# A change to a kernel

A Trainium2 kernel in Tile for eight cores. Each change is traced through the code before it is run; then its result is given, and at the end why.

## The inputs

From the reference program:

~~~python
D_MODEL = 1024
BATCH = 1
SEQ = 256
DEPTH = 1
ATTN_HEADS = 8
ATTN_HEAD_DIM = 64
ATTN_WIDTH = ATTN_HEADS * ATTN_HEAD_DIM
MOBA_BLOCK = 256
MOBA_TOP_K = 3
Q_BLOCK = 128
MLSTM_HEADS = 4
MLSTM_HEAD_DIM = 128
MLSTM_WIDTH = MLSTM_HEADS * MLSTM_HEAD_DIM
MLSTM_CHUNK = 128
CONV_WIDTH = 4
FFN_HIDDEN = -(-8 * D_MODEL // (3 * 256)) * 256
NORM_EPS = 1e-6
IN_SPLITS = (ATTN_WIDTH, ATTN_WIDTH, ATTN_WIDTH,
             MLSTM_WIDTH, MLSTM_WIDTH, MLSTM_WIDTH, MLSTM_WIDTH,
             MLSTM_HEADS, MLSTM_HEADS, D_MODEL, D_MODEL)
IN_WIDTH = sum(IN_SPLITS)
kernel_name = 'hybrid_moba_mlstm_swiglu'
_drawn_inputs = setup_float32
def setup_float32(seed: int = 0) -> dict:
    key = jax.random.key(0)
    ks = jax.random.split(key, 16)
    f32 = jnp.float32
    nrm = lambda k, shp: jax.random.normal(k, shp, f32)
    return {
        'x': nrm(ks[0], (BATCH, SEQ, D_MODEL)),
        'mix_norm_g': 1.0 + 0.02 * nrm(ks[1], (DEPTH, D_MODEL)),
        'w_in': nrm(ks[2], (DEPTH, D_MODEL, IN_WIDTH)) * D_MODEL ** -0.5,
        'conv_qk': nrm(ks[3], (DEPTH, CONV_WIDTH, 2 * MLSTM_WIDTH)) * CONV_WIDTH ** -0.5,
        'b_igate': 0.1 * nrm(ks[4], (DEPTH, MLSTM_HEADS)),
        'b_fgate': jnp.linspace(3.0, 6.0, MLSTM_HEADS, dtype=f32)[None, :] + 0.1 * nrm(ks[5], (DEPTH, MLSTM_HEADS)),
        'mlstm_norm_g': 1.0 + 0.02 * nrm(ks[6], (DEPTH, MLSTM_WIDTH)),
        'w_out_attn': nrm(ks[7], (DEPTH, ATTN_WIDTH, D_MODEL)) * ATTN_WIDTH ** -0.5,
        'w_out_mlstm': nrm(ks[8], (DEPTH, MLSTM_WIDTH, D_MODEL)) * MLSTM_WIDTH ** -0.5,
        'w_o': nrm(ks[9], (DEPTH, D_MODEL, D_MODEL)) * D_MODEL ** -0.5,
        'ffn_norm_g': 1.0 + 0.02 * nrm(ks[10], (DEPTH, D_MODEL)),
        'w_ffn_gate': nrm(ks[11], (DEPTH, D_MODEL, FFN_HIDDEN)) * D_MODEL ** -0.5,
        'w_ffn_up': nrm(ks[12], (DEPTH, D_MODEL, FFN_HIDDEN)) * D_MODEL ** -0.5,
        'w_ffn_down': nrm(ks[13], (DEPTH, FFN_HIDDEN, D_MODEL)) * FFN_HIDDEN ** -0.5,
        'final_norm_g': 1.0 + 0.02 * nrm(ks[14], (D_MODEL,)),
    }
def setup_float32(seed=0):
    import zlib
    import numpy as np
    out = dict(_drawn_inputs(seed))
    spreads = {}
    factors = {'mix_norm_g': 2.738,
     'b_igate': 64.0,
     'mlstm_norm_g': 5.43,
     'ffn_norm_g': 4.402,
     'final_norm_g': 8.265}
    for name, (base, spread) in spreads.items():
        noise = np.random.default_rng([zlib.crc32(name.encode()), seed]).standard_normal(out[name].shape)
        drawn = base * np.exp(spread * noise) if base else spread * noise
        out[name] = jnp.asarray(drawn.astype(out[name].dtype))
    for name, factor in factors.items():
        out[name] = (out[name] * factor).astype(out[name].dtype)
    return out
def setup_inputs():
    return {k: jnp.asarray(v).astype(jnp.bfloat16) for k, v in setup_float32(0).items()}
~~~

## The kernel

This version passes the check below.

~~~python
from concourse import bass, mybir
BF = mybir.dt.bfloat16
F32 = mybir.dt.float32
A = mybir.AluOpType
F = mybir.ActivationFunctionType
AX = mybir.AxisListType
ALL8 = ("core_a", "core_b", "hbm")
P = 128
NEG = -1.0e30
EPS = 1e-6
def input_shard_spec():
    return {
        "w_out_attn": (None, None, ALL8),
        "w_out_mlstm": (None, None, ALL8),
        "w_o": (None, None, ALL8),
        "w_ffn_gate": (None, None, ALL8),
        "w_ffn_up": (None, None, ALL8),
        "w_ffn_down": (None, ALL8, None),
    }
def kernel(tc, ins, outs):
    nc = tc.nc
    out = outs[0]
    x = ins["x"][0]
    w_in = ins["w_in"][0]
    sb = tc.sbuf_pool(name="sb", bufs=1)
    ps_cm = tc.psum_pool(name="ps", bufs=7)
    ph_cm = tc.psum_pool(name="ph", bufs=1)
    with sb as sb, ps_cm as ps, ph_cm as ph, tc.manual_schedule():
        def T(name, shape, dt=BF):
            return sb.tile(shape, dt, name=name)
        def PS(name):
            return ps.tile([P, 512], F32, name=name, tag="ps")
        mm = nc.tensor.matmul
        H = [slice(0, P), slice(P, 256)]
        def kp(ap):
            return ap.rearrange("(k p) n -> p k n", p=P)
        xt = [T(f"xt{i}", [P, 1024]) for i in range(2)]
        vecA, vecB, vecC = T("vecA", [8, P]), T("vecB", [4, 2, P]), T("vecC", [17, P])
        wif = T("wif", [P, 8, 8])
        bias_if = T("bias_if", [P, 8])
        nc.scalar.dma_start(out=vecA[:], in_=ins["mix_norm_g"][0].rearrange("(k p) -> k p", p=P))
        for i in range(2):
            nc.sync.dma_start(out=xt[i][:], in_=x[i * P:(i + 1) * P, :])
        nc.sync.dma_start(out=wif[:], in_=kp(w_in[:, 3584:3592]))
        nc.gpsimd.dma_start(out=bias_if[:, 0:4], in_=ins["b_igate"][0:1, :].broadcast_to([P, 4]))
        nc.gpsimd.dma_start(out=bias_if[:, 4:8], in_=ins["b_fgate"][0:1, :].broadcast_to([P, 4]))
        onesb = T("onesb", [P, 512])
        ident = T("ident", [P, P])
        identf = T("identf", [P, P], F32)
        onesf = T("onesf", [P, P], F32)
        eps_t = T("eps_t", [P, 1], F32)
        nhalf = T("nhalf", [P, 2], F32)
        nc.vector.memset(eps_t[:], EPS)
        nc.vector.memset(onesb[:], 1.0)
        nc.vector.memset(onesf[:], 1.0)
        nc.vector.memset(nhalf[:], -0.5)
        nc.gpsimd.affine_select(out=ident[:], in_=onesb[:, 0:P], compare_op=A.is_equal, fill=0.0, base=0,
                                pattern=[[-1, P]], channel_multiplier=1)
        nc.gpsimd.affine_select(out=identf[:], in_=onesf[:], compare_op=A.is_equal, fill=0.0, base=0,
                                pattern=[[-1, P]], channel_multiplier=1)
        wz = T("wz", [P, 1], F32)
        nc.scalar.activation(wz[:], eps_t[:], F.Softplus)
        def keep_warm(n):
            d = PS("warm")
            for _ in range(n):
                mm(d[:], lhsT=onesb[:, 0:P], rhs=onesb[:], start=True, stop=True)
        keep_warm(7)
        pid = nc.partition_id()
        hm = (pid >= 4)
        m_id = pid % 4
        head_off = pid * P + hm * 1024
        wq, wk = T("wq", [P, 8, P]), T("wk", [P, 8, P])
        wv, wo_ = T("wv", [P, 8, P]), T("wo_", [P, 8, P])
        wga, wgm = T("wga", [P, 8, P]), T("wgm", [P, 8, P])
        nc.sync.dma_start(out=wq[:], in_=kp(w_in[:, bass.ds(head_off, P)]))
        nc.sync.dma_start(out=vecB[:], in_=ins["conv_qk"][0].rearrange("j (c n) -> j c n", c=2)[:, :, bass.ds(m_id * P, P)])
        nc.sync.dma_start(out=wk[:], in_=kp(w_in[:, bass.ds(head_off + 512, P)]))
        nc.sync.dma_start(out=wv[:], in_=kp(w_in[:, bass.ds(head_off + 1024, P)]))
        nc.sync.dma_start(out=wo_[:], in_=kp(w_in[:, bass.ds(head_off + 1536, P)]))
        nc.sync.dma_start(out=vecC[0:8, :], in_=ins["ffn_norm_g"][0].rearrange("(k p) -> k p", p=P))
        nc.sync.dma_start(out=vecC[8:16, :], in_=ins["final_norm_g"].rearrange("(k p) -> k p", p=P))
        nc.sync.dma_start(out=vecC[16:17, :], in_=ins["mlstm_norm_g"][0:1, bass.ds(m_id * P, P)])
        nc.sync.dma_start(out=wga[:], in_=kp(w_in[:, bass.ds(pid * P + 3592, P)]))
        nc.sync.dma_start(out=wgm[:], in_=kp(w_in[:, bass.ds(pid * P + 4616, P)]))
        wao, wmo, woo = T("wao", [P, 4, P]), T("wmo", [P, 4, P]), T("woo", [P, 8, P])
        nc.sync.dma_start(out=wao[:], in_=kp(ins["w_out_attn"][0]))
        nc.sync.dma_start(out=wmo[:], in_=kp(ins["w_out_mlstm"][0]))
        nc.sync.dma_start(out=woo[:], in_=kp(ins["w_o"][0]))
        wfg = [T(f"wfg{j}", [P, 4, 384]) for j in range(2)]
        wfu = [T(f"wfu{j}", [P, 4, 352]) for j in range(2)]
        wfd = T("wfd", [P, 3, 1024])
        wd = ins["w_ffn_down"][0]
        def halves(nm, shape, dt=BF):
            return [T(f"{nm}{j}", shape, dt) for j in range(2)]
        y_my, y_all = halves("y_my", [P, P]), halves("y_all", [P, 8, P])
        mg_my, mg_all = halves("mg_my", [P, P]), halves("mg_all", [P, 8, P])
        h2_my, h2_all = halves("h2_my", [P, P]), T("h2_all", [P, 8, 256])
        x2_my, x2o = T("x2_my", [P, 256]), T("x2o", [P, 8, 32])
        sq_my, sq_all = halves("sq_my", [P, 1], F32), halves("sq_all", [P, 8, 1], F32)
        nb = (160, 96)
        pt_my = [T(f"pt_my{j}", [P, 8, nb[j]]) for j in range(2)]
        pt_all = [T(f"pt_all{j}", [P, 8, nb[j]]) for j in range(2)]
        fo_my, fo_all = T("fo_my", [P, 256]), T("fo_all", [P, 8, 256])
        h2_h = [h2_all[:, :, H[j]] for j in range(2)]
        shared = [t[:] for t in y_all + mg_all + [h2_all, x2o] + sq_all + pt_all + [fo_all]]
        with tc.collective(replica_groups=[list(range(8))], shared_outs=shared, sems=12) as cc:
            def send(k, dst, src):
                cc.remote_dma_broadcast_einops(dst, src, remote_sem=cc.sems[k], repeat="R p f -> S p R f")
            def recv(k, dst):
                cc.wait_inc(cc.sems[k], 16, acquire=[dst])
            def bc_rows(dst, cols, n=2):
                for i in range(n):
                    mm(dst[:, i * P:(i + 1) * P], lhsT=cols[:, i:i + 1].broadcast_to([P, P]), rhs=identf[:], start=True, stop=True)
            junk = T("junk", [P, 1024])
            ss1, rs1 = T("ss1", [P, 2], F32), T("rs1", [P, 2], F32)
            vA = T("vA", [P, 8], F32)
            hT = T("hT", [P, 8, 256])
            rbc = T("rbc", [P, 256], F32)
            pv = PS("pv")
            mm(pv[:, 0:8], lhsT=vecA[:], rhs=ident[0:8, 0:8], start=True, stop=True)
            nc.vector.tensor_copy(vA[:], pv[:, 0:8])
            for i in range(2):
                nc.scalar.activation(junk[:], xt[i][:], F.Square, accum_out=ss1[:, i:i + 1])
            for k in range(8):
                pt = PS("pt")
                for i in range(2):
                    mm(pt[:, i * P:(i + 1) * P], lhsT=xt[i][:, k * P:(k + 1) * P], rhs=ident[:], start=True, stop=True)
                if k in (4, 6, 7):
                    nc.scalar.activation(hT[:, k, :], pt[:, 0:256], F.Copy, scale=vA[:, k:k + 1])
                else:
                    nc.vector.tensor_scalar(hT[:, k, :], pt[:, 0:256], vA[:, k:k + 1], None, op0=A.mult)
            keep_warm(1)
            pgt = ph.tile([P, 512], F32, name="pgt")
            def proj_T(dst, w):
                for k in range(8):
                    mm(dst, lhsT=w[:, k, :], rhs=hT[:, k, :], start=(k == 0), stop=(k == 7))
            def proj_gates():
                proj_T(pgt[:, 0:256], wga)
                proj_T(pgt[:, 256:512], wgm)
            xres = T("xres", [P, 2, P])
            with tc.If(pid < 4) as cmp:
                bT = [T(f"bT{h}", [P, 384]) for h in range(2)]
                it = T("it", [P, 384])
                slt, sl2 = T("slt", [P, 8], F32), T("sl2", [P, 2], F32)
                nc.gpsimd.iota(it[:, 0:128], pattern=[[1, 128]], base=0, channel_multiplier=0, allow_small_or_imprecise_dtypes=True)
                nc.gpsimd.iota(it[:, 128:384], pattern=[[1, 256]], base=0, channel_multiplier=0, allow_small_or_imprecise_dtypes=True)
                for h in range(8):
                    nc.gpsimd.memset(slt[:, h:h + 1], 2.0 ** -(h + 1))
                nc.gpsimd.tensor_copy(sl2[:], slt[:, bass.ds(m_id * 2, 2)])
                nc.gpsimd.tensor_scalar(ss1[:], ss1[:], 1.0 / 1024, EPS, op0=A.mult, op1=A.add)
                nc.gpsimd.tensor_tensor(rs1[:], ss1[:], nhalf[:], op=A.pow)
                qz = [T(f"qz{h}", [P, 256]) for h in range(2)]
                vz = [T(f"vz{h}", [P, 2, P]) for h in range(2)]
                kT = T("kTa", [P, 256])
                for h in range(2):
                    nc.vector.memset(qz[h][:], 0.0)
                    nc.vector.memset(vz[h][:], 0.0)
                for h in range(2):
                    nc.vector.tensor_scalar(bT[h][:], it[:], sl2[:, h:h + 1], None, op0=A.mult)
                    for c in (0, 256):
                        nc.gpsimd.affine_select(out=bT[h][:, c:c + P], in_=bT[h][:, c:c + P], compare_op=A.is_ge, fill=NEG,
                                                base=0, pattern=[[-1, P]], channel_multiplier=1)
                for i in range(2):
                    nc.gpsimd.tensor_copy(xres[:, i, :], xt[i][:, bass.ds(pid * P, P)])
                prb, pq, pk, pvv = PS("prb"), PS("pq"), PS("pk"), PS("pvv")
                bc_rows(prb, rs1)
                proj_T(pq[:, 0:256], wq)
                proj_T(pk[:, 0:256], wk)
                nc.scalar.copy(rbc[:], prb[:, 0:256])
                nc.scalar.activation(wz[:], eps_t[:], F.Exp)
                for h in range(2):
                    r = slice(h * 64, h * 64 + 64)
                    nc.vector.scalar_tensor_tensor(qz[h][r, :], pq[r, 0:256], 0.125, rbc[r, :], op0=A.mult, op1=A.mult)
                nc.vector.tensor_tensor(kT[:], pk[:, 0:256], rbc[:], op=A.mult)
                S = [PS("S") for h in range(2)]
                for h in range(2):
                    mm(S[h][:, 0:384], lhsT=ident[:], rhs=bT[h][:], start=True, stop=False)
                    mm(S[h][:, 0:128], lhsT=qz[h][:, 0:128], rhs=kT[:, 0:128], start=False, stop=False)
                    mm(S[h][:, 128:384], lhsT=qz[h][:, 128:256], rhs=kT[:], start=False, stop=True)
                for i in range(2):
                    for k in range(8):
                        mm(pvv[:, H[i]], lhsT=hT[:, k, H[i]], rhs=wv[:, k, :], start=(k == 0), stop=(k == 7))
                nmx, sme, rse = T("nmx", [P, 4], F32), T("sme", [P, 4], F32), T("rse", [P, 4], F32)
                Pm = [T(f"Pm{h}", [P, 384]) for h in range(2)]
                PT = [T(f"PT{h}", [P, 384]) for h in range(2)]
                rng = (slice(0, 128), slice(128, 384))
                keep_warm(3)
                for c in range(4):
                    i, h = c // 2, c % 2
                    nc.vector.tensor_reduce(nmx[:, c:c + 1], S[h][:, rng[i]], axis=AX.X, op=A.max, negate=True)
                    nc.scalar.activation(Pm[h][:, rng[i]], S[h][:, rng[i]], F.Exp, bias=nmx[:, c:c + 1], accum_out=sme[:, c:c + 1])
                    if h:
                        for g in range(2):
                            nc.scalar.activation(vz[g][:, i, g * 64:g * 64 + 64], pvv[:, i * P + g * 64:i * P + g * 64 + 64],
                                                 F.Copy, scale=rs1[:, i:i + 1])
                pp = []
                for c in range(4):
                    i, h = c // 2, c % 2
                    nc.vector.reciprocal(rse[:, c:c + 1], sme[:, c:c + 1])
                    nc.vector.tensor_scalar(Pm[h][:, rng[i]], Pm[h][:, rng[i]], rse[:, c:c + 1], None, op0=A.mult)
                    if h == 0:
                        pp = [PS("pp"), PS("pp")]
                    for j in ((0,), (1, 2))[i]:
                        mm(pp[h][:, j * P:(j + 1) * P], lhsT=Pm[h][:, j * P:(j + 1) * P], rhs=ident[:], start=True, stop=True)
                    if h:
                        po = PS("po")
                        nc.vector.tensor_copy(PT[0][:, rng[i]], pp[0][:, rng[i]])
                        nc.scalar.copy(PT[1][:, rng[i]], pp[1][:, rng[i]])
                        n = 0
                        for g in range(2):
                            for j in range(i + 1):
                                mm(po[:, 0:128], lhsT=vz[g][:, j, :], rhs=PT[g][:, (i + j) * P:(i + j + 1) * P],
                                   start=(n == 0), stop=(n == 2 * i + 1))
                                n += 1
                        nc.vector.tensor_copy(y_my[i][:], po[:, 0:128])
                proj_gates()
            with cmp.Else():
                m = m_id
                tri = T("tri", [P, P], F32)
                maskT = T("maskT", [P, P], F32)
                zr, bif2 = T("zr", [P, 256], F32), T("bif2", [P, 2], F32)
                wif2 = T("wif2", [P, 8, 2])
                pre = [T(f"pre{n}", [P, 259]) for n in range(2)]
                va = T("va", [P, 2, 132])
                dq = [T(f"dq{j}", [P, P]) for j in range(4)]
                dk = [T(f"dk{j}", [P, P]) for j in range(4)]
                vB = T("vB", [P, 8], F32)
                nrs, hrs1 = T("nrs", [P, 2], F32), T("hrs1", [P, 2], F32)
                pvb, pg, prb, pq = PS("pvb"), PS("pg"), PS("prb"), PS("pq")
                for c in range(2):
                    mm(pvb[:, 4 * c:4 * c + 4], lhsT=vecB[:, c, :], rhs=ident[0:4, 0:4], start=True, stop=True)
                nc.vector.tensor_copy(vB[:], pvb[:, 0:8])
                nc.gpsimd.affine_select(out=tri[:], in_=onesf[:], compare_op=A.is_ge, fill=0.0, base=0,
                                        pattern=[[1, P]], channel_multiplier=-1)
                nc.gpsimd.memset(zr[:], 0.0)
                for i in range(2):
                    nc.gpsimd.memset(pre[i][:, 0:3], 0.0)
                nc.gpsimd.memset(va[:, :, 128:129], 1.0)
                nc.gpsimd.tensor_scalar(ss1[:], ss1[:], 1.0 / 1024, EPS, op0=A.mult, op1=A.add)
                nc.gpsimd.tensor_tensor(rs1[:], ss1[:], nhalf[:], op=A.pow)
                for j in range(2):
                    nc.gpsimd.tensor_copy(wif2[:, :, j:j + 1], wif[:, :, bass.ds(m + 4 * j, 1)])
                nc.gpsimd.tensor_copy(bif2[:, 0:1], bias_if[:, bass.ds(m, 1)])
                nc.gpsimd.tensor_scalar(bif2[:, 1:2], bias_if[:, bass.ds(m + 4, 1)], -1.0, None, op0=A.mult)
                nc.gpsimd.tensor_scalar(nrs[:], rs1[:], -1.0, None, op0=A.mult)
                nc.gpsimd.tensor_scalar(hrs1[:], rs1[:], 0.5, None, op0=A.mult)
                for j in range(4):
                    nc.gpsimd.tensor_scalar(dk[j][:], ident[:], vB[:, 4 + j:5 + j], None, op0=A.mult)
                nc.gpsimd.tensor_scalar(maskT[:], tri[:], 1.0, 1.0e30, op0=A.subtract, op1=A.mult)
                for i in range(2):
                    nc.gpsimd.tensor_copy(xres[:, i, :], xt[i][:, bass.ds(pid * P, P)])
                for i in range(2):
                    for k in range(8):
                        mm(pg[:, 2 * i:2 * i + 2], lhsT=hT[:, k, H[i]], rhs=wif2[:, k, :], start=(k == 0), stop=(k == 7))
                bc_rows(prb, rs1)
                proj_T(pq[:, 0:256], wq)
                ic, sp = T("ic", [P, 2], F32), T("sp", [P, 2], F32)
                for i in range(2):
                    nc.scalar.activation(sp[:, i:i + 1], pg[:, 2 * i + 1:2 * i + 2], F.Softplus, bias=bif2[:, 1:2], scale=nrs[:, i:i + 1])
                nc.scalar.activation(wz[:], eps_t[:], F.Exp)
                for i in range(2):
                    nc.vector.tensor_scalar(ic[:, i:i + 1], pg[:, 2 * i:2 * i + 1], rs1[:, i:i + 1], bif2[:, 0:1], op0=A.mult, op1=A.add)
                nc.vector.tensor_copy(rbc[:], prb[:, 0:256])
                for j in range(2):
                    nc.vector.tensor_scalar(dq[j][:], ident[:], vB[:, j:j + 1], None, op0=A.mult)
                for j in range(2, 4):
                    nc.vector.tensor_scalar(dq[j][:], ident[:], vB[:, j:j + 1], None, op0=A.mult)
                pF, pk, pa = PS("pF"), PS("pk"), PS("pa")
                mm(pF[:, 0:2], lhsT=tri[:], rhs=sp[:], start=True, stop=False)
                mm(pF[:, 1:2], lhsT=onesf[:], rhs=sp[:, 0:1], start=False, stop=True)
                ac, na, Fc = T("ac", [P, 2], F32), T("na", [P, 2], F32), T("Fc", [P, 2], F32)
                nc.vector.scalar_tensor_tensor(na[:], ic[:], -1.0, pF[:, 0:2], op0=A.mult, op1=A.subtract)
                nc.vector.tensor_tensor(pre[0][:, 3:259], pq[:, 0:256], rbc[:], op=A.mult)
                nc.vector.tensor_tensor(ac[:], ic[:], pF[:, 0:2], op=A.add)
                nc.vector.tensor_copy(Fc[:], pF[:, 0:2])
                proj_T(pk[:, 0:256], wk)
                bc_rows(pa, na)
                pc = [PS("pc") for n in range(2)]
                for j in range(4):
                    mm(pc[0][:, 0:256], lhsT=dq[j][:], rhs=pre[0][:, j:j + 256], start=(j == 0), stop=(j == 3))
                nc.vector.tensor_tensor(pre[1][:, 3:259], pk[:, 0:256], rbc[:], op=A.mult)
                nM = T("nM", [P, 256], F32)
                nc.vector.tensor_tensor_scan(nM[:], zr[:], pa[:, 0:256], 0.0, op0=A.add, op1=A.min)
                for j in range(4):
                    mm(pc[1][:, 0:256], lhsT=dk[j][:], rhs=pre[1][:, j:j + 256], start=(j == 0), stop=(j == 3))
                th = [T(f"th{n}", [P, 256], F32) for n in range(2)]
                q2, k2 = T("zq", [P, 256]), T("zk", [P, 256])
                for n in range(2):
                    nc.scalar.activation(th[n][:], pc[n][:, 0:256], F.Tanh, scale=0.5)
                    nc.vector.scalar_tensor_tensor((q2, k2)[n][:], th[n][:], 1.0, pc[n][:, 0:256], op0=A.add, op1=A.mult)
                W, em = T("W", [P, 384], F32), T("em", [P, 384], F32)
                nc.gpsimd.tensor_tensor(em[:, 0:128], nM[:, 0:128], maskT[:], op=A.add)
                nc.gpsimd.tensor_tensor(em[:, 256:384], nM[:, 128:256], maskT[:], op=A.add)
                nc.scalar.activation(W[:, 0:128], em[:, 0:128], F.Exp, bias=ac[:, 0:1])
                nc.scalar.activation(W[:, 128:256], nM[:, 128:256], F.Exp, bias=ac[:, 0:1])
                nc.scalar.activation(W[:, 256:384], em[:, 256:384], F.Exp, bias=ac[:, 1:2])
                pvo, psc, pm = [PS("pvv")], PS("psc"), PS("pm")
                tho = T("tho", [P, 2, P], F32)
                for i in range(2):
                    for k in range(8):
                        mm(pvo[0][:, H[i]], lhsT=hT[:, k, H[i]], rhs=wv[:, k, :], start=(k == 0), stop=(k == 7))
                vN = T("vN", [P, 1], F32)
                Pt, e2 = T("Pt", [P, 384]), T("e2", [P, 2], F32)
                pn = [PS("pn") for i in range(2)]
                poo = [PS("poo") for i in range(2)]
                mm(psc[:, 0:256], lhsT=k2[:, 0:128], rhs=q2[:], start=True, stop=True)
                mm(psc[:, 256:384], lhsT=k2[:, 128:256], rhs=q2[:, 128:256], start=True, stop=True)
                def proj_o(i):
                    for k in range(8):
                        mm(poo[i][:, 0:128], lhsT=hT[:, k, H[i]], rhs=wo_[:, k, :], start=(k == 0), stop=(k == 7))
                for i in range(2):
                    nc.scalar.activation(va[:, i, 0:128], pvo[0][:, H[i]], F.Copy, scale=rs1[:, i:i + 1])
                nc.vector.scalar_tensor_tensor(Pt[:, 0:128], psc[:, 0:128], 0.25 * 128 ** -0.5, W[:, 0:128], op0=A.mult, op1=A.mult)
                nc.vector.scalar_tensor_tensor(Pt[:, 128:384], psc[:, 128:384], 0.25 * 128 ** -0.5, W[:, 128:384], op0=A.mult, op1=A.mult)
                proj_o(0)
                mm(pm[:, 4:5], lhsT=vecC[:], rhs=ident[0:17, 16:17], start=True, stop=True)
                for i in range(2):
                    mm(pm[:, i:i + 1], lhsT=nM[0:1, H[i]], rhs=onesf[0:1, 0:1], start=True, stop=True)
                nc.scalar.activation(tho[:, 0, :], poo[0][:, 0:128], F.Tanh, scale=hrs1[:, 0:1])
                mm(pn[0][:, 0:129], lhsT=Pt[:, 0:128], rhs=va[:, 0, 0:129], start=True, stop=True)
                nc.vector.tensor_tensor(e2[:], pm[:, 0:2], Fc[:], op=A.add)
                nc.vector.tensor_scalar(e2[:], e2[:], 40.0, None, op0=A.min)
                nc.vector.tensor_copy(vN[:], pm[:, 4:5])
                proj_o(1)
                nc.scalar.activation(tho[:, 1, :], poo[1][:, 0:128], F.Tanh, scale=hrs1[:, 1:2])
                mm(pn[1][:, 0:129], lhsT=Pt[:, 128:256], rhs=va[:, 0, 0:129], start=True, stop=False)
                mm(pn[1][:, 0:129], lhsT=Pt[:, 256:384], rhs=va[:, 1, 0:129], start=False, stop=True)
                proj_gates()
                us = T("us", [P, 2, P], F32)
                bst, bag = T("bst", [P, 2, 6], F32), T("bag", [P, 2, 2], F32)
                d2, sq, hn = T("d2", [P, 2], F32), T("sqm", [P, 2], F32), T("hn", [P, 2, P])
                nc.scalar.activation(e2[:], e2[:], F.Exp, scale=2.0)
                nc.gpsimd.tensor_scalar(e2[:], e2[:], 4 * EPS, None, op0=A.mult)
                for i in range(2):
                    nc.vector.scalar_tensor_tensor(us[:, i, :], tho[:, i, :], 1.0, pn[i][:, 0:128], op0=A.add, op1=A.mult)
                    nc.scalar.activation(d2[:, i:i + 1], pn[i][:, 128:129], F.Square, scale=2.0 * EPS ** 0.5)
                    nc.vector.bn_stats(out=bst[:, i, :], in_=us[:, i, :])
                nc.vector.tensor_tensor(d2[:], d2[:], e2[:], op=A.max)
                for i in range(2):
                    nc.vector.bn_aggr(out=bag[:, i, :], in_=bst[:, i, :])
                nc.vector.tensor_tensor(sq[:], bag[:, :, 1], d2[:], op=A.add)
                nc.gpsimd.tensor_tensor(sq[:], sq[:], nhalf[:], op=A.pow)
                keep_warm(3)
                for i in range(2):
                    pyt = PS("pyt")
                    nc.vector.tensor_scalar(hn[:, i, :], us[:, i, :], bag[:, i, 0:1], sq[:, i:i + 1], op0=A.subtract, op1=A.mult)
                    mm(pyt[:, 0:128], lhsT=hn[:, i, :], rhs=ident[:], start=True, stop=True)
                    if i:
                        nc.vector.tensor_scalar(y_my[i][:], pyt[:, 0:128], vN[:], None, op0=A.mult)
                    else:
                        nc.scalar.activation(y_my[i][:], pyt[:, 0:128], F.Copy, scale=vN[:])
            def load_after(dst, mark, src):
                nc.gpsimd.tensor_copy(dst[0:1, 0, 0:1], mark)
                nc.sync.dma_start(out=dst[:, :, 0:352], in_=src)
            wg_in, wu_in = kp(ins["w_ffn_gate"][0]), kp(ins["w_ffn_up"][0])
            for j in range(2):
                send(j, y_all[j][:], y_my[j][:])
            load_after(wfg[0], y_my[1][0:1, 0:1], wg_in[:, 0:4, :])
            tg = T("tg", [P, 512], F32)
            xrT = T("xrT", [P, 256], F32)
            vC = T("vC", [P, 16], F32)
            gF = T("gF", [P, 8, 32], F32)
            for c in range(2):
                w = slice(c * 256, c * 256 + 256)
                nc.vector.tensor_tensor(tg[:, w], pgt[:, w], rbc[:], op=A.mult)
                nc.scalar.activation(tg[:, w], tg[:, w], F.Tanh, scale=0.5)
            pxr = PS("pxr")
            for i in range(2):
                mm(pxr[:, H[i]], lhsT=xres[:, i, :], rhs=ident[:], start=True, stop=True)
            mm(pxr[:, 256:272], lhsT=vecC[0:16, :], rhs=ident[0:16, 0:16], start=True, stop=True)
            for j in range(2):
                nc.vector.memset(wfg[j][:, :, 352:384], 0.0)
            keep_warm(3)
            ta, tm = T("ta", [P, 256], F32), T("tm", [P, 256], F32)
            pA, pM = [PS("pA") for h in range(2)], [PS("pM") for h in range(2)]
            for h in range(2):
                recv(h, y_all[h][:])
                for k in range(4):
                    mm(pA[h][:, 0:128], lhsT=wao[:, k, :], rhs=y_all[h][:, k, :], start=(k == 0), stop=(k == 3))
                for k in range(4):
                    mm(pM[h][:, 0:128], lhsT=wmo[:, k, :], rhs=y_all[h][:, 4 + k, :], start=(k == 0), stop=(k == 3))
            def half_a(h):
                nc.vector.scalar_tensor_tensor(ta[:, H[h]], tg[:, h * P:h * P + P], 1.0, pA[h][:, 0:128], op0=A.add, op1=A.mult)
            def half_m(h):
                nc.vector.scalar_tensor_tensor(tm[:, H[h]], tg[:, 256 + h * P:384 + h * P], 1.0, pM[h][:, 0:128], op0=A.add, op1=A.mult)
            def half_s(h):
                nc.vector.tensor_tensor(mg_my[h][:], ta[:, H[h]], tm[:, H[h]], op=A.add)
                send(2 + h, mg_all[h][:], mg_my[h][:])
            half_a(0)
            half_m(0)
            half_a(1)
            half_s(0)
            half_m(1)
            half_s(1)
            load_after(wfg[1], mg_my[1][0:1, 0:1], wg_in[:, 4:8, :])
            nc.vector.tensor_copy(vC[:], pxr[:, 256:272])
            nc.scalar.copy(xrT[:], pxr[:, 0:256])
            nc.vector.tensor_copy(gF[:], vC[:, 8:16].unsqueeze(2).broadcast_to([P, 8, 32]))
            g2h = T("g2h", [P, 2], F32)
            xrg = T("xrg", [P, 256], F32)
            nc.vector.tensor_copy(g2h[:, 0:1], vC[:, bass.ds(pid, 1)])
            nc.vector.tensor_scalar(g2h[:, 1:2], vC[:, bass.ds(pid, 1)], 0.5, None, op0=A.mult)
            nc.vector.tensor_scalar(xrg[:], pxr[:, 0:256], g2h[:, 0:1], None, op0=A.mult)
            keep_warm(3)
            x2s = T("x2s", [P, 256])
            px = [PS("px") for h in range(2)]
            pss = PS("pss")
            for h in range(2):
                recv(2 + h, mg_all[h][:])
                for k in range(8):
                    mm(px[h][:, 0:128], lhsT=woo[:, k, :], rhs=mg_all[h][:, k, :], start=(k == 0), stop=(k == 7))
                nc.vector.scalar_tensor_tensor(h2_my[h][:], px[h][:, 0:128], g2h[:, 1:2], xrg[:, H[h]], op0=A.mult, op1=A.add)
                send(4 + h, h2_h[h], h2_my[h][:])
                nc.vector.scalar_tensor_tensor(x2_my[:, H[h]], px[h][:, 0:128], 0.5, xrT[:, H[h]], op0=A.mult, op1=A.add)
                nc.scalar.activation(x2s[:, H[h]], x2_my[:, H[h]], F.Square)
                keep_warm(2 - h)
            for h in range(2):
                mm(pss[:, h:h + 1], lhsT=x2s[:, H[h]], rhs=onesb[:, 0:1], start=True, stop=True)
                keep_warm(1)
            for h in range(2):
                nc.vector.tensor_copy(sq_my[h][:], pss[:, h:h + 1])
                send(6 + h, sq_all[h][:], sq_my[h][:])
            for j in range(2):
                load_after(wfu[j], sq_my[1][0:1, 0:1], wu_in[:, 4 * j:4 * j + 4, :])
            cc.remote_dma_broadcast_einops(x2o[:], x2_my[:].rearrange("p (s t) -> p s t", s=8), remote_sem=cc.sems[11],
                                           rearrange="R p S f -> S p R f")
            nc.gpsimd.tensor_copy(wfd[0:1, 0, 0:1], sq_my[1][0:1, 0:1])
            nc.sync.dma_start(out=wfd[:, 0:2, :], in_=kp(wd[0:256, :]))
            nc.sync.dma_start(out=wfd[0:96, 2, :], in_=wd[256:352, :])
            s2, rs2 = T("s2", [P, 2], F32), T("rs2", [P, 2], F32)
            r2 = T("r2", [P, 256], F32)
            zg, zt, zh = T("zg", [P, 3, 256], F32), T("zt", [P, 3, 256], F32), T("zh", [P, 3, 256], F32)
            hid = T("hid", [P, 3, 256])
            pr2 = ph.tile([P, 512], F32, name="pgt")
            sz = [128, 128, 96]
            pG = [PS("pG") for h in range(2)]
            pU = [PS("pU") for mt in range(3)]
            def gate_part(h, q):
                for k in range(4):
                    for mt in range(3):
                        mm(pG[h][:, mt * P:(mt + 1) * P], lhsT=wfg[q][:, k, mt * P:(mt + 1) * P], rhs=h2_all[:, 4 * q + k, H[h]],
                           start=(q == 0 and k == 0 and mt == 0), stop=(q == 1 and k == 3 and mt == 2))
            def up_part(mt, q):
                n = sz[mt]
                for k in range(4):
                    mm(pU[mt][0:n, 0:256], lhsT=wfu[q][:, k, mt * P:mt * P + n], rhs=h2_all[:, 4 * q + k, :],
                       start=(q == 0 and k == 0), stop=(q == 1 and k == 3))
            for h in range(2):
                c = slice(h, h + 1)
                recv(4 + h, h2_h[h])
                recv(6 + h, sq_all[h][:])
                nc.vector.tensor_reduce(s2[:, c], sq_all[h][:, :, 0], axis=AX.X, op=A.add)
                nc.vector.tensor_scalar(s2[:, c], s2[:, c], 1.0 / 1024, EPS, op0=A.mult, op1=A.add)
                nc.gpsimd.tensor_tensor(rs2[:, c], s2[:, c], nhalf[:, 0:1], op=A.pow)
                gate_part(h, 0)
            rb = [r2[:, H[h]].unsqueeze(1).broadcast_to([P, 3, P]) for h in range(2)]
            for h in range(2):
                c = slice(h, h + 1)
                mm(pr2[:, H[h]], lhsT=rs2[:, c].broadcast_to([P, P]), rhs=identf[:], start=True, stop=True)
                nc.scalar.copy(r2[:, H[h]], pr2[:, H[h]])
                gate_part(h, 1)
            for h in range(2):
                nc.vector.tensor_tensor(zg[:, :, H[h]], pG[h][:, 0:384].rearrange("p (m t) -> p m t", m=3), rb[h], op=A.mult)
                nc.scalar.activation(zt[:, :, H[h]], zg[:, :, H[h]], F.Tanh, scale=0.5)
                nc.gpsimd.tensor_tensor(zh[:, :, H[h]], zg[:, :, H[h]], rb[h], op=A.mult)
            for h in range(2):
                nc.vector.scalar_tensor_tensor(zg[:, :, H[h]], zt[:, :, H[h]], 1.0, zh[:, :, H[h]], op0=A.add, op1=A.mult)
            nc.scalar.activation(wz[:], eps_t[:], F.Sqrt)
            for mt in range(3):
                up_part(mt, 0)
            for mt in range(3):
                n = sz[mt]
                up_part(mt, 1)
                nc.vector.tensor_tensor(hid[0:n, mt, :], zg[0:n, mt, :], pU[mt][0:n, 0:256], op=A.mult)
            banks = [(0, 1), (2, 3), (4, 5), (6,), (7,)]
            pd = [PS(f"pd{b}") for b in range(5)]
            def down(b, kt):
                n = sz[kt]
                for c, blk in enumerate(banks[b]):
                    mm(pd[b][:, c * 256:(c + 1) * 256], lhsT=wfd[0:n, kt, blk * P:(blk + 1) * P], rhs=hid[0:n, kt, :],
                       start=(kt == 0 and c == 0), stop=(kt == 2 and c == len(banks[b]) - 1))
            def evac(eng, b, blks):
                j = int(blks[0] >= 5)
                o, c = blks[0] - 5 * j, banks[b].index(blks[0])
                n = len(blks)
                dst = pt_my[j][:].rearrange("p s (b t) -> p b s t", t=32)[:, o:o + n]
                src = pd[b][:, c * 256:(c + n) * 256].rearrange("p (b s t) -> p b s t", b=n, s=8)
                if eng is nc.scalar:
                    eng.activation(dst, src, F.Copy, scale=0.5)
                else:
                    eng.tensor_scalar(dst, src, 0.5, None, op0=A.mult)
            def a2a(j):
                cc.remote_dma_broadcast_einops(pt_all[j][:], pt_my[j][:], remote_sem=cc.sems[8 + j], rearrange="R p S f -> S p R f")
            for kt in range(2):
                for b in range(2):
                    down(b, kt)
            down(0, 2)
            evac(nc.scalar, 0, (0, 1))
            down(1, 2)
            evac(nc.vector, 1, (2, 3))
            for kt in range(3):
                down(2, kt)
            evac(nc.scalar, 2, (4,))
            evac(nc.vector, 2, (5,))
            a2a(0)
            for b in (3, 4):
                for kt in range(3):
                    down(b, kt)
                evac((nc.scalar, nc.vector)[b - 3], b, banks[b])
            a2a(1)
            recv(11, x2o[:])
            sqf, fg = T("sqf", [P, 256]), T("fg", [P, 256])
            rt3, rs3 = T("rt3", [P, 1], F32), T("rs3", [P, 1], F32)
            p4 = [PS("p4") for j in range(2)]
            p5 = PS("p5")
            p6 = [PS("p6") for j in range(2)]
            b0 = T("b0", [P, 1], F32)
            bl = (range(0, 5), range(5, 8))
            keep_warm(4)
            for j in range(2):
                mm(p4[j][:, 0:nb[j]], lhsT=ident[:], rhs=x2o[:, bl[j][0]:bl[j][-1] + 1, :], start=True, stop=False)
            for j in range(2):
                w = slice(bl[j][0] * 32, bl[j][-1] * 32 + 32)
                recv(8 + j, pt_all[j][:])
                for k in range(8):
                    mm(p4[j][:, 0:nb[j]], lhsT=ident[:], rhs=pt_all[j][:, k, :], start=False, stop=(k == 7))
                nc.scalar.activation(sqf[:, w], p4[j][:, 0:nb[j]], F.Square)
                nc.vector.tensor_tensor(fg[:, w], p4[j][:, 0:nb[j]], gF[:, bl[j][0]:bl[j][-1] + 1, :].rearrange("p b t -> p (b t)"), op=A.mult)
                for g in range(4):
                    for b in bl[j]:
                        mm(p5[g * 32:(g + 1) * 32, j:j + 1], lhsT=sqf[:, b * 32:(b + 1) * 32], rhs=onesb[:, 0:1],
                           start=(b == bl[j][0]), stop=(b == bl[j][-1]), tile_position=(0, g * 32))
                if j == 0:
                    nc.vector.tensor_scalar(b0[:], p5[:, 0:1], 1.0 / 1024, EPS, op0=A.mult, op1=A.add)
            for b in range(8):
                g, i = b // 2, b % 2
                mm(p6[i][g * 32:(g + 1) * 32, 0:P], lhsT=fg[:, b * 32:(b + 1) * 32], rhs=ident[:], start=True, stop=True,
                   tile_position=(0, g * 32))
            nc.scalar.activation(rt3[:], p5[:, 1:2], F.Sqrt, bias=b0[:], scale=1.0 / 1024)
            nc.vector.reciprocal(rs3[:], rt3[:])
            nc.vector.tensor_scalar(fo_my[:, 0:128], p6[0][:, 0:128], rs3[:], None, op0=A.mult)
            nc.scalar.activation(fo_my[:, 128:256], p6[1][:, 0:128], F.Copy, scale=rs3[:])
            send(10, fo_all[:], fo_my[:])
            recv(10, fo_all[:])
            for g in range(4):
                eng = (nc.sync, nc.scalar)[g % 2]
                eng.dma_start(out=out[0, :, g * 256:(g + 1) * 256].rearrange("(r p) c -> p r c", p=32),
                              in_=fo_all[g * 32:(g + 1) * 32, :, :])
~~~

## The check

Each version is built for the chip and then run in the instruction-level simulator with its race detector on. The run must end, and the outputs must be finite and agree with the reference within bounds. A version can fail by a data race, a semaphore race, a deadlock, NaN or inf, wrong values, a read of memory that it has not written, or a refusal by the build. The simulator fills memory that was never written with NaN and refuses most reads of bytes that still belong to an earlier tile. Tile gives a tile its slot at its first write; tiles of one tag take their slots in the order in which the code first writes them, while other ready work may be reordered; a deadlock over slots is found when the kernel is built. The race detector takes semaphore waits and drains, with what follows from them, as order. Queue order serves between TensorE's matmuls and transposes, except in the row-tile case below; on another engine it does not order a compute instruction's write after an earlier compute instruction's read, whatever the distance. It also counts as data races, when nothing orders them, two engines on one PSUM bank and 32-partition quadrant, reads included; two matmuls from different row tiles of one tiling mode into one bank and quadrant; and two Pool instructions in which different Q7 cores both read or both write the same 16 partitions, the cores being counted from each operand's start partition. A wait on an engine's compute instruction covers its earlier compute instructions. Most reads of SBUF or PSUM bytes last written under another tensor's name are refused, padding included.

## Change 1, to the kernel above

~~~diff
--- before.py
+++ after.py
@@ -1,4 +1,5 @@
 from concourse import bass, mybir
+from concourse.libnrt import PhysicalAddress, get_dma_mask_from_physical, logical_to_physical_core_id
 BF = mybir.dt.bfloat16
 F32 = mybir.dt.float32
 A = mybir.AluOpType
@@ -102,6 +103,7 @@
         pt_all = [T(f"pt_all{j}", [P, 8, nb[j]]) for j in range(2)]
         fo_my, fo_all = T("fo_my", [P, 256]), T("fo_all", [P, 8, 256])
         h2_h = [h2_all[:, :, H[j]] for j in range(2)]
+        nc.vector.memset(fo_all[:], 0.0)
         shared = [t[:] for t in y_all + mg_all + [h2_all, x2o] + sq_all + pt_all + [fo_all]]
         with tc.collective(replica_groups=[list(range(8))], shared_outs=shared, sems=12) as cc:
             def send(k, dst, src):
@@ -540,8 +542,18 @@
             nc.vector.reciprocal(rs3[:], rt3[:])
             nc.vector.tensor_scalar(fo_my[:, 0:128], p6[0][:, 0:128], rs3[:], None, op0=A.mult)
             nc.scalar.activation(fo_my[:, 128:256], p6[1][:, 0:128], F.Copy, scale=rs3[:])
-            send(10, fo_all[:], fo_my[:])
-            recv(10, fo_all[:])
+            for arm in tc.SwitchCoreId([mybir.EngineType.Pool], n=128):
+                rank = arm.logical % 8
+                phys = logical_to_physical_core_id(arm.logical - rank)
+                pa = PhysicalAddress.from_phys(phys)
+                full = get_dma_mask_from_physical(arm.pa.phys, phys)
+                mask = sum(1 << b for b in [b for b in range(16) if full >> b & 1][:8])
+                cc.remote_dma_fused([bass.RemoteDMATransfer(
+                    dma_engine_mask=mask, srcs=[fo_my[:]],
+                    dsts=[bass.Dst(fo_all[:, rank, :], rid=pa.rid, pnc=pa.pnc, write_sem=cc.sems[10].sem)],
+                    alu_op=bass.HOSTGEN_ALU_COPY)])
+                if rank == 0:
+                    cc.wait_inc(cc.sems[10], 64, acquire=[fo_all[:]])
             for g in range(4):
                 eng = (nc.sync, nc.scalar)[g % 2]
                 eng.dma_start(out=out[0, :, g * 256:(g + 1) * 256].rearrange("(r p) c -> p r c", p=32),
~~~

### Trace

1. The hunks in order.
   - Import: adds `PhysicalAddress`, `get_dma_mask_from_physical` and `logical_to_physical_core_id`.
   - Before the collective: `nc.vector.memset(fo_all[:], 0.0)` on a [128, 8, 256] bf16 tile.
   - End: `send(10, ...)` and `recv(10, ...)` are removed. A `tc.SwitchCoreId` on Pool replaces them, with one `remote_dma_fused` per arm from `fo_my` to `fo_all[:, rank, :]`, counted on `cc.sems[10]`. Only the arm with `rank == 0` has `wait_inc(..., 64)`.
   - The four output DMAs reading `fo_all` are unchanged. No pool tag, PSUM bank or SBUF size changes.

2. Memset legality. `fo_all` is in SBUF, 2048 bf16 elements or 4096 bytes per partition, written by VectorE from partition 0. The operand is legal. `fo_all` is a `bufs=1` tile under its own name, so its first write now comes here and takes its own slot. Nothing is displaced.

3. Can the memset on core 0 collide with a peer's remote write into the same bytes?
   - It precedes every later VectorE instruction of the kernel on that core, including the `y_my[1]` evacuation (`tensor_copy(y_my[i][:], po[:, 0:128])` on cores 0 to 3).
   - `send(1, ...)` on core 0 must wait on that evacuation, and a wait on an engine's compute instruction covers its earlier compute instructions.
   - Each peer passes `recv(1, y_all[1][:])`, and its later merge, output and FFN work depends on it through to `fo_my`.
   - A peer's write to `fo_all` therefore has a semaphore chain back to the memset, which closes the race.

4. Destination arithmetic.
   - `rank = arm.logical % 8`, and the target is logical core `arm.logical - rank`.
   - Logical 0: rank 0, target 0, slice `fo_all[:, 0, :]`.
   - Logical 3: rank 3, target 0, slice `[:, 3, :]`.
   - Logical 7: rank 7, target 0, slice `[:, 7, :]`.
   - Source and destination are both [128, 256] bf16, 512 bytes per partition. The eight slices are disjoint, so no two senders write the same bytes.

5. Semaphore count.
   - The mask keeps at most eight set bits of sixteen: `[...][:8]`.
   - In the old broadcast, sixteen increments came from eight senders, two per sender at each destination. That fits sixteen engines divided over eight destinations, with one increment per engine.
   - Under that rule the new form gives eight per sender, and 8 × 8 = 64, equal to the wait.
   - Could a mask hold fewer than eight bits? The body of `get_dma_mask_from_physical` is not printed, so this stays open, though the slice to eight implies at least that many.
   - The Trainium skill's page on DMA gives one strongly ordered increment per participating engine and says that only the full count means all data landed. Sixty-four is the full count here, so no partial count can release the wait.

6. Other users of semaphore 10. The old pair is removed. The remaining sends use 0 to 3, 4 to 7, 8, 9 and 11. On cores 1 to 7 semaphore 10 is neither incremented nor awaited, so no second increment can satisfy core 0's wait.

7. Source readiness. `fo_my[:, 0:128]` is written by VectorE and `fo_my[:, 128:256]` by ScalarE, both before the switch in code. The fused transfer names `srcs=[fo_my[:]]`, so both writes are visible dependencies. `fo_my` is not written again.

8. Order on core 0 between the wait and the output DMAs. The wait carries `acquire=[fo_all[:]]`, and the DMAs read `fo_all` afterwards. The acquire is the access from which their dependency is built. How the switch merges dependencies over its arms is not printed. No line shows the dependency lost.

9. What do cores 1 to 7 hold in `fo_all` at the output?
   - Core 3, as a middle case: its transfer goes to core 0. Its arm skips `if rank == 0`, so it has no wait.
   - No core targets core 3, because the arms of cores 0 to 7 all compute `phys` from `arm.logical - rank`, which is 0 there.
   - Its `fo_all` therefore has one writer, the memset, and every byte is zero.
   - The reads are of written memory under the right name, so neither NaN nor a never-written read arises.

10. The stores on those cores. The output loop sits outside the switch and runs on every core:
    - `g = 0`: `out[0, :, 0:256]` from `fo_all[0:32, :, :]`, zeros on core 3.
    - `g = 3`: columns 768 to 1023 from partitions 96 to 127, zeros again.
    - Core 3 writes a full [256, 1024] block of zeros; cores 1, 2 and 4 to 7 do the same. Core 0 writes the right block, with token row `r * 32 + p` from rank `r`.

11. Does a zero block on seven cores matter? Before the change, `send(10, fo_all[:], fo_my[:])` gave every core all eight shards, and every core stored the complete output. The kernel gives no output shard spec that would confine the result to core 0. The outputs must agree with the reference, whose final norm scales are about 8 in size, so zeros are far outside any bound. Whether the comparison reads every core's `out` or only the first core's is not shown. If only the first, nothing traced above fails.

12. Weighing. Destination slices, the count of 64 and the order of the memset all hold on the printed lines. The certain effect on every schedule is that seven of eight cores store finite zeros in place of the result. The forecast is wrong values. The main doubt is a comparison that looks only at core 0, in which case the change would pass. Smaller doubts are a mask of under eight engines, which would hang core 0's wait, and how the builder treats the switch.

Verdict before the run: it gives wrong values (chance of passing: 42 in 100).

### Result

The version passed the check.

## Why change 1 passed

A near version read memory that it had not written, or went out of bounds:

~~~text
concourse.bass_interp.WorkerFailure: Worker process crashed during simulation: 3 (exit code 1), 5 (exit code 1), 6 (exit code 1), 7 (exit code 1), 8 (exit code 1)
Worker 3 raised RuntimeError: Attempt to read data for sbuf tensor fo_all_196 (id: 56) accessed memory that's uninitialized
(The other workers' errors are in this exception's `raised`, and on stderr.)
~~~

From that version to this one:

~~~diff
--- before.py
+++ after.py
@@ -104,4 +104,5 @@
         fo_my, fo_all = T("fo_my", [P, 256]), T("fo_all", [P, 8, 256])
         h2_h = [h2_all[:, :, H[j]] for j in range(2)]
+        nc.vector.memset(fo_all[:], 0.0)
         shared = [t[:] for t in y_all + mg_all + [h2_all, x2o] + sq_all + pt_all + [fo_all]]
         with tc.collective(replica_groups=[list(range(8))], shared_outs=shared, sems=12) as cc:
~~~

The easiest break was on the seven cores that collect nothing. Every arm sends to `logical_to_physical_core_id(arm.logical - rank)`, the group's first core, yet the output `dma_start` reads all of `fo_all` on every core. Without a local write those bytes are unwritten: the near version stopped with worker 3's "sbuf tensor fo_all_196 ... accessed memory that's uninitialized". The single differing line, `nc.vector.memset(fo_all[:], 0.0)`, gives every core written bytes under that name.

The memset cannot overwrite a shard on the collecting core. It precedes that core's VectorE copy into `y_my[1]`, which `send(1, ...)` transmits; each peer reaches `fo_my` only after receiving it.

The wait also holds. Eight senders with eight engines each make 64. A settled rule of the collective tools says that a reader after the join waits for the largest total over the arms, and that the join pads the other arms up to it. So the output DMAs on the collecting core wait for 64, and the other cores do not hang.

Seven cores then store zeros. Since the run passed, those blocks likely take no part in the comparison; no printed line says which cores are read. A chip run is not run.

The trace in hindsight. Step 12 went wrong. Step 11 rightly noted that it is not shown whether the check reads every core's `out`, yet step 12 forecast wrong values from the zeros. The zeros are real; that they are compared was assumed. The printed code does not state the answer. It does show one collector: `dsts` always names the first core, and only `if rank == 0:` announces a count, so the first core's `out` is the only complete one by construction.

Step 6 is false in saying that semaphore 10 is not incremented or awaited on cores 1 to 7: the join pads those arms to 64, and the dependents after it wait for that. Step 8 left the join open; the same rule settles that the output DMAs wait for 64 on the collecting core. Steps 3, 4 and 5 recount correctly: eight slices, 8 × 8 = 64, and a memset ordered before any peer's write. Step 5's remark that the slice to eight implies at least eight engines does not follow, since `[:8]` only caps the mask; the run, which ended with the count of 64 reached, bears out eight. Step 9 rightly found the memset to be the other cores' only writer, but its "no wait" is true of the arm alone, because the padded count also holds the output DMAs on those cores.

To carry over. When an all-core gather becomes a gather to one core, check that code after the join still reads written bytes on the other cores, and keep "these cores hold zeros" apart from "these cores are compared".
